# A change to a kernel

A Trainium2 kernel in raw Bass for eight cores. Each change is traced through the code before it is run; then its result is given, and at the end why.

## The inputs

From the reference program:

~~~python
D_MODEL = 1024
BATCH = 8
SEQ = 4096
DEPTH = 1
PLE_DIM = 256
D_FF = 2816
D_MIX = D_MODEL
CHUNK = 128
GM_HEADS = 4
GM_HEAD_DIM = 128
GM_WIDTH = GM_HEADS * GM_HEAD_DIM
SB_HEADS = 8
SB_HEAD_DIM = 64
SB_WIDTH = SB_HEADS * SB_HEAD_DIM
SB_BLOCK = 128
MIX_IN_WIDTH = 2 * GM_WIDTH + 3 * SB_WIDTH
EPS = 1e-6
kernel_name = "hybrid_gmlp_stickbreaking_macaron_block"
def setup_inputs(seed: int = 0) -> dict:
    key = jax.random.key(seed)
    ks = jax.random.split(key, 18)
    f32 = jnp.float32
    def nrm(k, shape, fan_in):
        return jax.random.normal(k, shape, f32) * (fan_in ** -0.5)
    def gain(k, shape):
        return jnp.ones(shape, f32) + 0.05 * jax.random.normal(k, shape, f32)
    return {
        "x": jax.random.normal(ks[0], (BATCH, SEQ, D_MODEL), f32),
        "p": jax.random.normal(ks[1], (DEPTH, BATCH, SEQ, PLE_DIM), f32),
        "ffn1_norm": gain(ks[2], (DEPTH, D_MODEL)),
        "ffn1_w_in": nrm(ks[3], (DEPTH, D_MODEL, 2 * D_FF), D_MODEL),
        "ffn1_w_out": nrm(ks[4], (DEPTH, D_FF, D_MODEL), D_FF),
        "mix_norm": gain(ks[5], (DEPTH, D_MODEL)),
        "w_mix_in": nrm(ks[6], (DEPTH, D_MODEL, MIX_IN_WIDTH), D_MODEL),
        "gmlp_v_norm": gain(ks[7], (DEPTH, GM_WIDTH)),
        "gmlp_w_s": nrm(ks[8], (DEPTH, GM_HEADS, CHUNK, CHUNK), CHUNK),
        "gmlp_b": jnp.ones((DEPTH, GM_HEADS, CHUNK), f32) + 0.1 * jax.random.normal(ks[9], (DEPTH, GM_HEADS, CHUNK), f32),
        "w_mix_out": nrm(ks[10], (DEPTH, D_MIX, D_MODEL), D_MIX),
        "ffn2_norm": gain(ks[11], (DEPTH, D_MODEL)),
        "ffn2_w_in": nrm(ks[12], (DEPTH, D_MODEL, 2 * D_FF), D_MODEL),
        "ffn2_w_out": nrm(ks[13], (DEPTH, D_FF, D_MODEL), D_FF),
        "ple_norm": gain(ks[14], (DEPTH, D_MODEL)),
        "ple_w_gate": nrm(ks[15], (DEPTH, D_MODEL, D_MODEL), D_MODEL),
        "ple_w_proj": nrm(ks[16], (DEPTH, PLE_DIM, D_MODEL), PLE_DIM),
        "final_norm": gain(ks[17], (D_MODEL,)),
    }
~~~

## The kernel

This version passes the check below. Parts that the changes do not touch are left out, as marked.

~~~python
import numpy as np
import concourse.bass as bass
import concourse.mybir as mybir
from concourse.bass_utils import run_bass_kernel_spmd
F32 = mybir.dt.float32
BF16 = mybir.dt.bfloat16
AF = mybir.ActivationFunctionType
ALU = mybir.AluOpType
D = 1024
DFF = 2816
NFF = DFF // 128
# ... lines 12 to 22 stand in the diff
    __slots__ = ("name", "w", "r")
    def __init__(self, name):
        self.name = name
        self.w = None
        self.r = {}
class Op:
    __slots__ = ("eng", "seq", "fn", "waits", "needed", "dma", "val")
class Sched:
    def __init__(self):
        self.q = {e: [] for e in ENGS}
        self.ncomp = {e: 0 for e in ENGS}
        self.obs = {e: {} for e in ENGS}
        self.dma_cnt = {}
    def op(self, eng, fn, reads=(), writes=(), dma=None, extra=()):
        o = Op()
        o.eng = eng
        o.fn = fn
        o.dma = dma
        o.needed = False
        o.val = 0
        waits = {}
        obs = self.obs[eng]
        def need(p):
            if p.dma is None:
                key = p.eng
                if p.eng == eng and eng == "pe" and dma is None:
                    return
            else:
                key = "dma:" + p.dma
# ... lines 52 to 69 left out
        o.waits = list(waits.values())
        if dma is None:
# ... lines 72 to 74 left out
        else:
            self.dma_cnt[dma] = self.dma_cnt.get(dma, 0) + 1
            o.seq = self.dma_cnt[dma]
            key = "dma:" + dma
# ... lines 79 to 85 left out
        self.q[eng].append(o)
        return o
    def emit(self, nc, block):
        sems = {e: nc.alloc_semaphore("s_" + e) for e in ENGS}
        dsems = {c: nc.alloc_semaphore("d_" + c) for c in self.dma_cnt}
        for e in ENGS:
            v = 0
            for o in self.q[e]:
                if o.dma is None and o.needed:
                    v += 1
                    o.val = v
        def runner(ename):
            def f(eng):
                for o in self.q[ename]:
                    for p in o.waits:
                        if p.dma is None:
                            eng.wait_ge(sems[p.eng], p.val)
                        else:
                            eng.wait_ge(dsems[p.dma], 16 * p.seq)
                    ins = o.fn(eng)
                    if o.dma is not None:
                        ins.then_inc(dsems[o.dma], 16)
                    elif o.needed:
# ... lines 109 to 114 left out
        block.sync(runner("sp"))
class Buf:
    __slots__ = ("ap", "res", "chan")
    def __init__(self, ap, res, chan=None):
        self.ap = ap
        self.res = res if isinstance(res, list) else [res]
        self.chan = chan
def f_mm(out, lhsT, rhs, start, stop, skip=False):
    if skip:
        return lambda e: e.matmul(out, lhsT, rhs, start=start, stop=stop, skip_group_check=True)
    return lambda e: e.matmul(out, lhsT, rhs, start=start, stop=stop)
def f_act(out, in_, func, bias=None, scale=None, accum_out=None):
    kw = {}
    if bias is not None:
        kw["bias"] = bias
    if scale is not None:
        kw["scale"] = scale
    if accum_out is not None:
        kw["accum_out"] = accum_out
    return lambda e: e.activation(out, in_, func, **kw)
def f_copy(out, in_):
    return lambda e: e.tensor_copy(out, in_)
def f_acopy(out, in_):
    return lambda e: e.activation(out, in_, AF.Copy)
def f_tt(out, in0, in1, op):
    return lambda e: e.tensor_tensor(out, in0, in1, op)
def f_ts(out, in0, s1, s2, op0, op1=None):
    if op1 is None:
        return lambda e: e.tensor_scalar(out, in0, s1, None, op0)
    return lambda e: e.tensor_scalar(out, in0, s1, s2, op0, op1)
def f_stt(out, in0, scalar, in1, op0, op1):
    return lambda e: e.scalar_tensor_tensor(out, in0, scalar, in1, op0, op1)
# ... lines 147 to 150 left out
def f_memset(ap, v):
    return lambda e: e.memset(ap, v)
def f_dma(out, in_):
    return lambda e: e.dma_start(out=out, in_=in_)
def tile_unit_order():
    order = []
    for fi in (0, 1):
        pass
    def ffn_units(fi):
        u = []
        for c in range(NFF):
            u.append(("in", fi, c, 0))
            u.append(("in", fi, c, 1))
        for j in range(8):
            for piece in range(3):
                u.append(("out", fi, j, piece))
        return u
    order += ffn_units(0)
    for oc in range(4):
        order.append(("mi_u", oc))
    for kp in range(4):
        order.append(("mi_gv", kp))
    for qc in range(4):
        order.append(("mi_q", qc))
    for kc in range(4):
        order.append(("mi_k", kc))
    for kp in range(4):
        order.append(("mi_v", kp))
    for j in range(8):
        order.append(("mo", j))
    order += ffn_units(1)
    for j in range(8):
        if j % 4 == 0:
            order.append(("pp", j // 4))
        order.append(("pg", j))
    return order
def unit_cols(u):
    if u[0] == "out":
        return (min(u[3] * 8 + 8, NFF) - u[3] * 8) * 128
    return 1024
def build(NT, interleave_on=True):
    nc = bass.Bass("TRN2", target_bir_lowering=False)
    S_TOK = NT * T
    def din(name, shape):
        return nc.dram_tensor(name, shape, F32, kind="ExternalInput").ap()
    order = tile_unit_order()
    NU = len(order)
# ... lines 198 to 200 left out
    wpk_d = din("wpk", [NU, 128, 1024])
# ... lines 202 to 205 left out
    outT_d = nc.dram_tensor("outT", [D, S_TOK], F32, kind="ExternalOutput").ap()
    uidx = {u: i for i, u in enumerate(order)}
    wscr = nc.dram_tensor("wscr", [NU, 128, 1024], BF16).ap()
    hscr = nc.dram_tensor("hscr", [NT, D, T], F32).ap()
    kvscr = nc.dram_tensor("kvscr", [NT, 128, 4096], BF16).ap()
    off = [(nc.sbuf_base + 63) // 64 * 64]
    top = nc.sbuf_top
    def salloc(name, shape, dtype, at=None):
        esz = 4 if dtype == F32 else 2
        n = 1
        for s in shape[1:]:
            n *= s
        nbytes = n * esz
        if at is None:
            o = off[0]
            off[0] += (nbytes + 63) // 64 * 64
            assert off[0] <= top, "SBUF overflow %d > %d" % (off[0], top)
        else:
            o = at
        return nc.alloc_sbuf_tensor_at(name, shape, dtype, offset=o), o
    scanm, _ = salloc("scanm", [128, 640], BF16)
    ones_bf, _ = salloc("ones_bf", [128, 128], BF16)
    ones_bf = ones_bf[:, :]
    g32, _ = salloc("g32", [128, 40], F32)
    gvg, _ = salloc("gvg", [128, 512], F32)
    bbc, _ = salloc("bbc", [128, 4, 128], F32)
    wsT, _ = salloc("wsT", [128, 4, 128], BF16)
    ssq, _ = salloc("ssq", [128, 4], F32)
    rs1, _ = salloc("rs1", [128, 4], F32)
    junk, _ = salloc("junk", [128, 4], F32)
# ... lines 236 to 248 stand in the diff
    ring = [salloc("ring%d" % i, [128, 1024], BF16)[0] for i in range(RING)]
# ... lines 250 to 256 stand in the diff
    guT = salloc("guT", [128, 4, T], BF16, at=scr_off)[0]
    guT_res = [scr_res[i] for i in range(4)]
    gvn = salloc("gvn", [128, 4, T], BF16, at=scr_off + 4096)[0]
    gvn_res = [scr_res[4 + i] for i in range(4)]
    print("SBUF used %d of %d" % (off[0], top))
    zp = [nc.alloc_psum_tensor("zp%d" % i, [128, 1024], F32) for i in range(2)]
    hbank = [nc.alloc_psum_tensor("bank%d" % i, [128, 512], F32) for i in range(4, 8)]
    banks = [zp[0][:, 0:512], zp[0][:, 512:1024], zp[1][:, 0:512], zp[1][:, 512:1024]] + [b[:, :] for b in hbank]
    bank_res = [Res("bank%d" % i) for i in range(8)]
    R_const = Res("const")
# ... lines 267 to 274 stand in the diff
    hscr_res = [[Res("hscr%d_%d" % (t, g)) for g in range(4)] for t in range(NT)]
    P_res = [Res("P%d" % i) for i in range(NP)]
    A_res = [Res("A%d" % i) for i in range(NA)]
# ... lines 278 to 285 stand in the diff
    ring_res = [Res("ring%d" % i) for i in range(RING)]
    ssq_res = Res("ssq")
    rs1_res = Res("rs1")
# ... lines 289 to 296 stand in the diff
    class DryRing:
        def __init__(self):
            self.stream = []
# ... lines 300 to 307 stand in the diff
            def __init__(self, ids):
                self.ids = ids
                self.i = 0
            def next(self):
                b = self.ids[self.i % len(self.ids)]
                self.i += 1
                return Buf(banks[b], bank_res[b])
# ... lines 315 to 327 stand in the diff
            else:
                S.op(eng, f_copy(out, in_), reads=reads, writes=writes)
        S.op("sp", f_dma(cst[:, :], cst_d[:, :]), writes=scr_res[0:4], dma="c0")
        S.op("sp", f_dma(g32[:, :], norms_d[:, :]), writes=[R_g], dma="c1")
# ... lines 332 to 341 stand in the diff
        S.op("dve", f_ts(gvg[:, :], gvg[:, :], float(np.sqrt(512.0)), None, ALU.mult), reads=[misc_res], writes=[misc_res])
        for h in range(4):
            S.op("dve", f_tt(wsT[:, h, :], wsm[:, h, :], cst[:, 0:128], ALU.mult), reads=scr_res[0:6], writes=[misc_res])
        rr_i = [0]
        def square(hb, k):
            S.op("act", f_act(sqb[k][:, :], hTb[hb][:, k, :], AF.Square), reads=[hT_resb[hb][k]], writes=[sq_res[k]])
        def warm_ln():
            S.op("act", f_act(junk[:, 0:1], biasc[:, 2:3], AF.Ln), reads=[R_const], writes=[junk_res])
        def norm_scale(bp):
            ssb = bp.next()
            r = rr_i[0] % 2
            rr_i[0] += 1
            for k in range(8):
                S.op("pe", f_mm(ssb.ap, ones_bf, sqb[k][:, :], k == 0, k == 7), reads=[sq_res[k], R_const], writes=ssb.res)
            S.op("act", f_act(rrb[r][:, :], ssb.ap, AF.Ln, bias=biasc[:, 0:1]), reads=ssb.res + [R_const], writes=[rr_res[r]])
            S.op("act", f_act(rrb[r][:, :], rrb[r][:, :], AF.Exp, scale=-0.5), reads=[rr_res[r]], writes=[rr_res[r]])
            return r
        def norm_apply(ni, hb, k, r, out, out_res):
            S.op("dve", f_stt(out, hTb[hb][:, k, :], g32[:, ni * 8 + k:ni * 8 + k + 1], rrb[r][:, :], ALU.mult, ALU.mult),
                 reads=[hT_resb[hb][k], rr_res[r], R_g], writes=[out_res])
        def norm(ni, hb, bp, r=None):
            if r is None:
                r = norm_scale(bp)
            for k in range(8):
                norm_apply(ni, hb, k, r, xnT[:, k, :], xnT_res[k])
        def proj_group(us, src, src_res, bp):
            ws = [rg.get(u) for u in us]
            bks = [bp.next() for _ in us]
            for k in range(8):
                for w, bk in zip(ws, bks):
                    S.op("pe", f_mm(bk.ap, w.ap[:, k * 128:(k + 1) * 128], src[:, k, :], k == 0, k == 7),
                         reads=w.res + [src_res[k]], writes=bk.res)
# ... lines 374 to 381 left out
        def proj8(w, src, src_res, bank):
            for k in range(8):
                S.op("pe", f_mm(bank.ap, w.ap[:, k * 128:(k + 1) * 128], src[:, k, :], k == 0, k == 7),
                     reads=w.res + [src_res[k]], writes=bank.res)
        def ffn_gen(fi, ni, hb, bp, r=None):
            hT = hTb[hb]
            hT_res = hT_resb[hb]
            norm(ni, hb, bp, r)
            yield
            first = proj_group([("in", fi, 0, 0), ("in", fi, 0, 1), ("in", fi, 1, 0)], xnT, xnT_res, bp)
            yield
            for c in range(NFF):
                if c == 0:
                    bg, bu = first[0], first[1]
                else:
                    if c == 1:
                        bg = first[2]
                    else:
                        wg = rg.get(("in", fi, c, 0))
                        bg = bp.next()
                        proj8(wg, xnT, xnT_res, bg)
                        yield
                    wu = rg.get(("in", fi, c, 1))
                    bu = bp.next()
                    proj8(wu, xnT, xnT_res, bu)
                i = c % 2
                ef = efb[i][:, :]
# ... lines 409 to 415 stand in the diff
                step_pending()
            for j in range(8):
                by = bp.next()
                for piece in range(3):
                    w = rg.get(("out", fi, j, piece))
                    c0 = piece * 8
                    c1 = min(c0 + 8, NFF)
                    for c in range(c0, c1):
                        ci = c - c0
                        S.op("pe", f_mm(by.ap, w.ap[:, ci * 128:(ci + 1) * 128], hid[:, c, :], c == 0, c == NFF - 1),
                             reads=w.res + [scr_res[c]], writes=by.res)
                    if piece < 2:
                        yield
                S.op("dve", f_stt(hT[:, j, :], by.ap, 0.5, hT[:, j, :], ALU.mult, ALU.add), reads=by.res + [hT_res[j]], writes=[hT_res[j]])
                if j == 7:
                    warm_ln()
# ... lines 432 to 472 stand in the diff
                for k in range(8):
# ... lines 474 to 503 stand in the diff
                for k in range(8):
# ... lines 505 to 511 stand in the diff
                bk = bp.next()
# ... lines 513 to 523 stand in the diff
            avb = Buf(banks[4], bank_res[4])
            kvs = {}
            kvn = [0]
            old = [m for m in range(NI) if items[m][1] < ti]
            def kv_load(q):
                if q >= len(old):
                    return
                m = old[q]
                hp, c = items[m]
                i = q % NKV
                S.op("sp", f_dma(kvb[i][:, :], kvscr[c, :, hp * 1024:(hp + 1) * 1024]), reads=[kvscr_res[c]], writes=[kvb_res[i]], dma="kv%d" % i)
                kvs[m] = (kvb[i][:, :], [kvb_res[i]])
            for m in range(NI):
                if items[m][1] == ti:
                    kvs[m] = (kvcur[:, items[m][0], :], [kvcur_res[items[m][0]]])
            for q in range(NKV):
                kv_load(q)
            nextq = [NKV]
            def width(n):
                m, b = divmod(n, 4)
                return (b + 1) * 128 if items[m][1] == ti else T
            def carry(n):
                m, b = divmod(n, 4)
                i = n % NP
                if items[m][1] == ti:
                    S.op("act", f_acopy(Pb[i][:, :, T:T + 1], biasc[:, 2:4].unsqueeze(2)), reads=[R_const], writes=[P_res[i]])
                else:
                    w0 = T - width(n - 4)
                    j = (n - 4) % NP
                    S.op("act", f_acopy(Pb[i][:, :, T:T + 1], Pb[j][:, :, w0:w0 + 1]), reads=[P_res[j]], writes=[P_res[i]])
            def s1(n):
                m, b = divmod(n, 4)
                hp, c = items[m]
# ... lines 557 to 560 left out
                for h in range(2):
                    S.op("pe", f_mm(z[:, h * T + w0:(h + 1) * T], qT[h * 64:(h + 1) * 64, hp, b * 128:(b + 1) * 128],
                                    kv[h * 64:(h + 1) * 64, 0:T - w0], True, True),
                         reads=kvr + [qT_res[hp]], writes=[zr[h]])
                zz = z[:, :].rearrange("p (h c) -> p h c", h=2)[:, :, w0:T]
                S.op("act", f_act(zz, zz, AF.Sigmoid, scale=-1.0), reads=zr, writes=zr)
            def s2(n):
# ... lines 568 to 572 left out
                for h in range(2):
# ... lines 574 to 577 left out
                    S.op("dve", f_scan(P[:, h, w0:T][:, ::-1], z[:, h * T + w0:(h + 1) * T][:, ::-1], mk[:, ::-1],
                                       P[:, h, T:T + 1], ALU.mult, ALU.max),
                         reads=[bank_res[2 * (n % 2) + h], P_res[i], R_const], writes=[P_res[i]])
                S.op("pool", f_tt(Ab[n % NA][:, :, 0:T - w0], P[:, :, w0 + 1:T + 1], P[:, :, w0:T], ALU.subtract),
                     reads=[P_res[i]], writes=[A_res[n % NA]])
            def s3(n):
                m, b = divmod(n, 4)
                w = width(n)
                A = Ab[n % NA]
                AT = ATb[m % 2]
                if w == T:
                    S.op("sp", f_dmat(AT[:, :, b * 128:(b + 1) * 128], A[:, :, :].rearrange("p h c -> p (h c)")),
                         reads=[A_res[n % NA]], writes=[AT_res[m % 2][b]], dma="t%d0" % (n % NA))
                else:
                    for h in range(2):
                        S.op("sp", f_dmat(AT[:, 4 * h:4 * h + b + 1, b * 128:(b + 1) * 128], A[:, h, 0:w]),
                             reads=[A_res[n % NA]], writes=[AT_res[m % 2][b]], dma="t%d%d" % (n % NA, h))
            def s4(m):
                hp, c = items[m]
                kv, kvr = kvs[m]
                AT = ATb[m % 2]
                for j in range(4):
                    t0 = j * 128 if c == ti else 0
                    for h in range(2):
                        S.op("pe", f_mm(avb.ap[h * 64:(h + 1) * 64, t0:T], kv[:, 512 + j * 128 + h * 64:512 + j * 128 + (h + 1) * 64],
# ... lines 603 to 609 stand in the diff
            for n in range(N + 9):
                if n == 0:
                    for q in range(2):
                        carry(q)
                if n < N:
                    s1(n)
                if n + 2 < N:
                    carry(n + 2)
                if 0 <= n - 1 < N:
                    s2(n - 1)
                if 0 <= n - 3 < N:
                    s3(n - 3)
                if n >= 8 and n % 4 == 0 and (n - 8) // 4 < NI:
# ... lines 623 to 635 stand in the diff
        def load_p(ti):
            for kk in range(2):
                S.op("sp", f_dma(stp[kk][:, :], pT_d[kk * 128:(kk + 1) * 128, ti * T:(ti + 1) * T]), writes=[stp_res[kk]], dma="p%d" % kk)
        def ple_gen(hb, bp, after):
            hT = hTb[hb]
            hT_res = hT_resb[hb]
            norm(3, hb, bp)
            yield
            first = proj_group([("pg", 0), ("pg", 1)], xnT, xnT_res, bp)
            yield
            for j in range(8):
                if j < 2:
                    bg = first[j]
                else:
                    wgt = rg.get(("pg", j))
                    bg = bp.next()
                    proj8(wgt, xnT, xnT_res, bg)
                    yield
                if j % 4 == 0:
                    w = rg.get(("pp", j // 4))
                bpj = bp.next()
                for kk in range(2):
                    c0 = kk * 512 + (j % 4) * 128
                    S.op("pe", f_mm(bpj.ap, w.ap[:, c0:c0 + 128], pT[:, kk, :], kk == 0, kk == 1), reads=w.res + [pT_res[kk]], writes=bpj.res)
                ef = efb[j % 2][:, :]
                er = [ef_res[j % 2]]
                S.op("act", f_act(ef, bg.ap, AF.Sigmoid), reads=bg.res, writes=er)
                S.op("dve", f_tt(ef, ef, bpj.ap, ALU.mult), reads=er + bpj.res, writes=er)
                S.op("pool", f_tt(hT[:, j, :], hT[:, j, :], ef, ALU.add), reads=er + [hT_res[j]], writes=[hT_res[j]])
                if after is not None and j < 4:
                    square(after, 2 * j)
                    square(after, 2 * j + 1)
                if after is not None and j == 5:
                    pre_r.append(norm_scale(bp))
                yield
        pre_r = []
        out_ops = []
        def final_gen(ti, hb, bp):
            for k in range(8):
                square(hb, k)
                if k % 2:
                    yield
            yield
            r = norm_scale(bp)
            yield
            for g in range(4):
                for k in (2 * g, 2 * g + 1):
                    norm_apply(4, hb, k, r, hTb[hb][:, k, :], hT_resb[hb][k])
                o = S.op("sp", f_dma(outT_d[g * 256:(g + 1) * 256, ti * T:(ti + 1) * T].rearrange("(k p) t -> p k t", p=128),
                                     hTb[hb][:, 2 * g:2 * g + 2, :]), reads=[hT_resb[hb][2 * g], hT_resb[hb][2 * g + 1]], dma="o%d" % g)
                out_ops.append(o)
                yield
        def back_gen(ti, hb, bp, after, r=None):
            load_p(ti)
            for _ in ffn_gen(1, 2, hb, bp, r):
                yield
            for kk in range(2):
                emit_copy("pool", pT[:, kk, :], stp[kk][:, :], [stp_res[kk]], [pT_res[kk]])
            for _ in ple_gen(hb, bp, after):
                yield
            pending.append(final_gen(ti, hb, bp))
        def interleave(key, ga, gb):
            if dry:
                na = run(ga)
                nb = run(gb)
# ... lines 701 to 707 stand in the diff
                while done_b < target:
                    next(gb)
# ... lines 710 to 768 stand in the diff
            S.op("sp", lambda e: e.nop(), extra=out_ops[-4:])
    dr = DryRing()
    program(DrySched(), dr, True)
    stream = dr.stream
    seen = set()
    first_occ = []
# ... lines 775 to 800 stand in the diff
            self.consumed += 1
            lim = min(idx + RING - 4, len(stream))
            while self.loaded < lim:
                L = self.loaded
                uu = stream[L]
                ui = uidx[uu]
# ... lines 807 to 825 stand in the diff
            sl = idx % RING
            return Buf(ring[sl], ring_res[sl])
    program(S, Ring(), False)
    with nc.Block() as block:
        S.emit(nc, block)
    return nc
_CACHE = {}
def _consts():
    c = np.zeros((128, 768), np.float32)
    i = np.arange(128)
    c[:, 0:128] = np.where(i[:, None] <= i[None, :], 1.0, 0.0)
    c[:, 640:768] = np.where(i[None, :] >= i[:, None], 1.0, 0.0)
    return c
def _pack(w):
    order = tile_unit_order()
    pk = np.zeros((len(order), 128, 1024), np.float32)
    byk = lambda a, c0, n: a.reshape(a.shape[0] // 128, 128, a.shape[1])[:, :, c0:c0 + n].transpose(1, 0, 2)
    for i, u in enumerate(order):
        kind = u[0]
        if kind == "in":
            v = byk(w["w_in"][u[1]], u[3] * DFF + u[2] * 128, 128)
        elif kind == "out":
            v = byk(w["w_out"][u[1]], u[2] * 128, 128)[:, u[3] * 8:u[3] * 8 + 8]
        elif kind in ("mi_u", "mi_q", "mi_k"):
            v = byk(w["mi"], {"mi_u": 0, "mi_q": 1024, "mi_k": 1536}[kind] + u[1] * 128, 128)
        elif kind in ("mi_gv", "mi_v"):
            v = byk(w["mi"], {"mi_gv": 512, "mi_v": 2048}[kind], 512)[:, 2 * u[1]:2 * u[1] + 2]
        elif kind == "mo":
            v = byk(w["mo"], u[1] * 128, 128)
        elif kind == "pg":
# ... lines 856 to 860 left out
def make_in_maps(inputs, NT, cores):
    f = lambda a: np.ascontiguousarray(np.asarray(a, dtype=np.float32))
    S_TOK = NT * T
    norms = np.concatenate([
# ... lines 865 to 885 left out
    x = np.asarray(inputs["x"])
    p = np.asarray(inputs["p"])
    maps = []
    for b in cores:
# ... lines 890 to 892 left out
        maps.append(m)
    return maps
def kernel(**inputs):
    NT = 8
    if NT not in _CACHE:
        _CACHE[NT] = build(NT)
    nc = _CACHE[NT]
    in_maps = make_in_maps(inputs, NT, list(range(8)))
    res = run_bass_kernel_spmd(nc, in_maps, core_ids=list(range(8)))
    out = np.stack([np.ascontiguousarray(np.asarray(r["outT"], dtype=np.float32).T) for r in res.results], axis=0)
    return out
~~~

## The check

Each version is built for the chip and then run in the instruction-level simulator with its race detector on. The run must end, and the outputs must be finite and agree with the reference within bounds. A version can fail by a data race, a semaphore race, a deadlock, NaN or inf, wrong values, a read of memory that it has not written, or a refusal by the build. The simulator fills memory that was never written with NaN and refuses most reads of bytes that still belong to an earlier tile.

## Change 1, to the kernel above

~~~diff
--- before.py
+++ after.py
@@ -12,11 +12,9 @@
 T = 512
 EPS = 1e-6
 RING = 12
-NF = 3
 NP = 4
 NA = 3
 NKV = 3
-DELAY = 1
 EARLY = 0.94
 ENGS = ("pe", "act", "dve", "pool", "sp")
 class Res:
@@ -236,13 +234,15 @@
     biasc, _ = salloc("biasc", [128, 4], F32)
     kvcur, _ = salloc("kvcur", [128, 4, 1024], BF16)
     kvb = [salloc("kvb%d" % i, [128, 1024], BF16)[0] for i in range(NKV)]
-    qT, _ = salloc("qT", [128, 4, T], BF16)
+    qTb = [salloc("qT%d" % i, [128, 4, T], BF16)[0] for i in range(2)]
     hTb = [salloc("hT%d" % i, [128, 8, T], F32)[0] for i in range(3)]
     xnT, _ = salloc("xnT", [128, 8, T], BF16)
-    mixedT, _ = salloc("mixedT", [128, 8, T], BF16)
+    gmo = [salloc("gmo%d" % i, [128, 4, T], BF16)[0] for i in range(2)]
+    sbo, _ = salloc("sbo", [128, 4, T], BF16)
     pT, _ = salloc("pT", [128, 2, T], BF16)
     hid, scr_off = salloc("hid", [128, NFF, T], BF16)
     efb = [salloc("ef%d" % i, [128, T], F32)[0] for i in range(2)]
+    upb = [salloc("up%d" % i, [128, T], F32)[0] for i in range(2)]
     sqb = [salloc("sq%d" % i, [128, T], BF16)[0] for i in range(8)]
     rrb = [salloc("rr%d" % i, [128, T], F32)[0] for i in range(2)]
     stp = [salloc("stp%d" % i, [128, T], F32)[0] for i in range(2)]
@@ -250,7 +250,6 @@
     Pb = [salloc("P%d" % i, [128, 2, T + 1], F32)[0] for i in range(NP)]
     Ab = [salloc("A%d" % i, [128, 2, T], BF16)[0] for i in range(NA)]
     ATb = [salloc("AT%d" % i, [128, 8, T], BF16)[0] for i in range(2)]
-    fst_t = [salloc("fst%d" % i, [128, 1024], F32)[0] for i in range(NF)]
     cst = salloc("cst", [128, 768], F32, at=scr_off)[0]
     wsm = salloc("wsm", [128, 4, 128], F32, at=scr_off + 4096)[0]
     scr_res = [Res("scr%d" % i) for i in range(NFF)]
@@ -267,8 +266,9 @@
     R_g = Res("g32")
     hT_resb = [[Res("hT%d_%d" % (i, k)) for k in range(8)] for i in range(3)]
     xnT_res = [Res("xnT%d" % k) for k in range(8)]
-    mixedT_res = [Res("mixedT%d" % k) for k in range(8)]
-    qT_res = [Res("qT%d" % k) for k in range(4)]
+    gmo_res = [[Res("gmo%d_%d" % (i, k)) for k in range(4)] for i in range(2)]
+    sbo_res = [Res("sbo%d" % k) for k in range(4)]
+    qTb_res = [[Res("qT%d_%d" % (i, k)) for k in range(4)] for i in range(2)]
     kvcur_res = [Res("kvcur%d" % k) for k in range(4)]
     kvb_res = [Res("kvb%d" % k) for k in range(NKV)]
     kvscr_res = [Res("kvscr%d" % t) for t in range(NT)]
@@ -278,8 +278,7 @@
     AT_res = [[Res("AT%d_%d" % (i, b)) for b in range(4)] for i in range(2)]
     pT_res = [Res("pT%d" % k) for k in range(2)]
     ef_res = [Res("ef%d" % i) for i in range(2)]
-    gvt = efb[0]
-    gvt_res = ef_res[0]
+    up_res = [Res("up%d" % i) for i in range(2)]
     sq_res = [Res("sq%d" % i) for i in range(8)]
     rr_res = [Res("rr%d" % i) for i in range(2)]
     stp_res = [Res("stp%d" % i) for i in range(2)]
@@ -289,8 +288,6 @@
     junk_res = Res("junk")
     misc_res = Res("misc")
     wscr_res = [Res("wscr%d" % i) for i in range(NU)]
-    fst = [(fst_t[i], [Res("fst%d" % i)]) for i in range(NF)]
-    cast_eng = ("dve", "pool", "act")
     class DrySched:
         def op(self, *a, **k):
             return None
@@ -300,8 +297,6 @@
         def get(self, u):
             self.stream.append(u)
             return Buf(ring[0], ring_res[0])
-        def prime(self):
-            pass
     counts = {}
     def program(S, rg, dry):
         class BankPool:
@@ -315,13 +310,6 @@
         allbanks = BankPool(list(range(8)))
         pools = {}
         pools["side"] = BankPool([5, 6, 7])
-        evac_i = [0]
-        mode = {"inter": False}
-        def evac_eng():
-            evac_i[0] += 1
-            if mode["inter"]:
-                return "dve"
-            return "act" if evac_i[0] % 2 else "dve"
         def emit_copy(eng, out, in_, reads, writes):
             if eng == "act":
                 S.op("act", f_acopy(out, in_), reads=reads, writes=writes)
@@ -332,10 +320,9 @@
         S.op("sp", f_dma(gvg[:, :], gvn_d.partition_broadcast(128)), writes=[misc_res], dma="c2")
         S.op("sp", f_dma(bbc[:, :, :].rearrange("p h t -> p (h t)"), gb_d.partition_broadcast(128)), writes=[misc_res], dma="c3")
         S.op("sp", f_dma(wsm[:, :, :], gws_d[:, :, :]), writes=scr_res[4:6], dma="c4")
-        rg.prime()
         S.op("dve", f_memset(ones_bf, 1.0), writes=[R_const])
         S.op("dve", f_memset(biasc[:, 0:1], 1024.0 * EPS), writes=[R_const])
-        S.op("dve", f_memset(biasc[:, 1:2], 512.0 * EPS), writes=[R_const])
+        S.op("dve", f_memset(biasc[:, 1:2], 2048.0 * EPS), writes=[R_const])
         S.op("dve", f_memset(biasc[:, 2:4], 1.0), writes=[R_const])
         S.op("dve", f_copy(scanm[:, :], cst[:, 128:768]), reads=scr_res[0:4], writes=[R_const])
         S.op("dve", f_ts(g32[:, :], g32[:, :], 32.0, None, ALU.mult), reads=[R_g], writes=[R_g])
@@ -409,7 +396,8 @@
                 er = [ef_res[i]]
                 S.op("act", f_act(ef, bg.ap, AF.Sigmoid), reads=bg.res, writes=er)
                 S.op("dve", f_tt(ef, ef, bg.ap, ALU.mult), reads=er + bg.res, writes=er)
-                S.op("dve", f_tt(hid[:, c, :], ef, bu.ap, ALU.mult), reads=er + bu.res, writes=[scr_res[c]])
+                S.op("act", f_acopy(upb[i][:, :], bu.ap), reads=bu.res, writes=[up_res[i]])
+                S.op("pool", f_tt(hid[:, c, :], ef, upb[i][:, :], ALU.mult), reads=er + [up_res[i]], writes=[scr_res[c]])
                 step_pending()
                 yield
             while pending:
@@ -432,41 +420,49 @@
                 square(hb, j)
                 if j < 7:
                     yield
+        def hbuf(t):
+            return 0 if t == 0 else 1 if t % 2 else 2
         def load_x(ti):
-            hb = ti % 2
+            hb = hbuf(ti)
             for g in range(4):
                 S.op("sp", f_dma(hTb[hb][:, 2 * g:2 * g + 2, :],
                                  xT_d[g * 256:(g + 1) * 256, ti * T:(ti + 1) * T].rearrange("(k p) t -> p k t", p=128)),
-                     writes=[hT_resb[hb][2 * g], hT_resb[hb][2 * g + 1]], dma="x%d" % g)
+                     writes=[hT_resb[hb][2 * g], hT_resb[hb][2 * g + 1]], dma="x%d_%d" % (hb, g))
         def h_pieces(ti, g):
             return hscr[ti, g * 256:(g + 1) * 256, :].rearrange("(k p) t -> p k t", p=128)
         def spill_h(ti):
-            hb = ti % 2
+            hb = hbuf(ti)
             for g in range(4):
                 S.op("sp", f_dma(h_pieces(ti, g), hTb[hb][:, 2 * g:2 * g + 2, :]),
-                     reads=[hT_resb[hb][2 * g], hT_resb[hb][2 * g + 1]], writes=[hscr_res[ti][g]], dma="hs%d" % g)
+                     reads=[hT_resb[hb][2 * g], hT_resb[hb][2 * g + 1]], writes=[hscr_res[ti][g]], dma="hs%d_%d" % (hb, g))
         def load_h(ti, hb):
             for g in range(4):
                 S.op("sp", f_dma(hTb[hb][:, 2 * g:2 * g + 2, :], h_pieces(ti, g)), reads=[hscr_res[ti][g]],
-                     writes=[hT_resb[hb][2 * g], hT_resb[hb][2 * g + 1]], dma="hl%d" % g)
+                     writes=[hT_resb[hb][2 * g], hT_resb[hb][2 * g + 1]], dma="hl%d_%d" % (hb, g))
         def front_gen(ti, bp, r=None):
-            for _ in ffn_gen(0, 0, ti % 2, bp, r):
-                yield
-            norm(1, ti % 2, bp)
+            for _ in ffn_gen(0, 0, hbuf(ti), bp, r):
+                yield
+            norm(1, hbuf(ti), bp)
             yield
         def run(gen):
             n = 0
             for _ in gen:
                 n += 1
             return n
-        def mix_front(ti, nxt):
-            hb = ti % 2
-            bp = allbanks
+        def gelu2(out, bk, i, writes):
+            ef = efb[i][:, :]
+            er = [ef_res[i]]
+            S.op("act", f_act(ef, bk.ap, AF.Erf, scale=float(np.sqrt(0.5))), reads=bk.res, writes=er)
+            S.op("dve", f_stt(out, ef, 1.0, bk.ap, ALU.add, ALU.mult), reads=er + bk.res, writes=writes)
+        def mix_front_gen(ti, nxt, bp):
+            qT = qTb[ti % 2]
+            qT_res = qTb_res[ti % 2]
             for oc in range(4):
                 w = rg.get(("mi_u", oc))
                 bk = bp.next()
                 proj8(w, xnT, xnT_res, bk)
-                S.op("act", f_act(guT[:, oc, :], bk.ap, AF.Gelu), reads=bk.res, writes=[guT_res[oc]])
+                gelu2(guT[:, oc, :], bk, oc % 2, [guT_res[oc]])
+                yield
             wv = [rg.get(("mi_gv", kp)) for kp in range(4)]
             for tb in range(4):
                 bk = bp.next()
@@ -474,30 +470,31 @@
                     w = wv[k // 2]
                     S.op("pe", f_mm(bk.ap, xnT[:, k, tb * 128:(tb + 1) * 128], w.ap[:, (k % 2) * 512:(k % 2 + 1) * 512], k == 0, k == 7),
                          reads=w.res + [xnT_res[k]], writes=bk.res)
-                S.op("act", f_act(gvn[:, tb, :], bk.ap, AF.Gelu), reads=bk.res, writes=[gvn_res[tb]])
-                S.op("act", f_act(efb[1][:, :], gvn[:, tb, :], AF.Square, accum_out=ssq[:, tb:tb + 1]),
-                     reads=[gvn_res[tb]], writes=[ef_res[1], ssq_res])
-            S.op("act", f_act(rs1[:, 0:4], ssq[:, 0:4], AF.Ln, bias=biasc[:, 1:2]), reads=[ssq_res, R_const], writes=[rs1_res])
-            S.op("act", f_act(rs1[:, 0:4], rs1[:, 0:4], AF.Exp, scale=-0.5), reads=[rs1_res], writes=[rs1_res])
-            for tb in range(4):
-                S.op("dve", f_stt(gvn[:, tb, :], gvn[:, tb, :], rs1[:, tb:tb + 1], gvg[:, :], ALU.mult, ALU.mult),
-                     reads=[gvn_res[tb], rs1_res, misc_res], writes=[gvn_res[tb]])
+                gelu2(gvn[:, tb, :], bk, tb % 2, [gvn_res[tb]])
+                S.op("act", f_act(efb[tb % 2][:, :], gvn[:, tb, :], AF.Square, accum_out=ssq[:, tb:tb + 1]),
+                     reads=[gvn_res[tb]], writes=[ef_res[tb % 2], ssq_res])
+                yield
             for qc in range(4):
                 w = rg.get(("mi_q", qc))
                 bk = bp.next()
                 proj8(w, xnT, xnT_res, bk)
-                if qc % 2:
-                    S.op("act", f_act(qT[:, qc, :], bk.ap, AF.Copy, scale=0.125), reads=bk.res, writes=[qT_res[qc]])
-                else:
-                    S.op("dve", f_ts(qT[:, qc, :], bk.ap, 0.125, None, ALU.mult), reads=bk.res, writes=[qT_res[qc]])
+                S.op("act", f_act(qT[:, qc, :], bk.ap, AF.Copy, scale=0.125), reads=bk.res, writes=[qT_res[qc]])
+                square(nxt, 2 * qc)
+                square(nxt, 2 * qc + 1)
+                yield
+            S.op("act", f_act(rs1[:, 0:4], ssq[:, 0:4], AF.Ln, bias=biasc[:, 1:2]), reads=[ssq_res, R_const], writes=[rs1_res])
+            S.op("act", f_act(rs1[:, 0:4], rs1[:, 0:4], AF.Exp, scale=-0.5), reads=[rs1_res], writes=[rs1_res])
+            pre_r.append(norm_scale(bp))
+            for tb in range(4):
+                S.op("dve", f_stt(gvn[:, tb, :], gvn[:, tb, :], rs1[:, tb:tb + 1], gvg[:, :], ALU.mult, ALU.mult),
+                     reads=[gvn_res[tb], rs1_res, misc_res], writes=[gvn_res[tb]])
+            yield
             for kc in range(4):
                 w = rg.get(("mi_k", kc))
                 bk = bp.next()
                 proj8(w, xnT, xnT_res, bk)
-                emit_copy(evac_eng(), kvcur[:, kc, 0:512], bk.ap, bk.res, [kvcur_res[kc]])
-            for k in range(8):
-                square(nxt, k)
-            pre_r.append(norm_scale(bp))
+                emit_copy("act", kvcur[:, kc, 0:512], bk.ap, bk.res, [kvcur_res[kc]])
+                yield
             wv = [rg.get(("mi_v", kp)) for kp in range(4)]
             for tb in range(4):
                 bk = bp.next()
@@ -505,7 +502,8 @@
                     w = wv[k // 2]
                     S.op("pe", f_mm(bk.ap, xnT[:, k, tb * 128:(tb + 1) * 128], w.ap[:, (k % 2) * 512:(k % 2 + 1) * 512], k == 0, k == 7),
                          reads=w.res + [xnT_res[k]], writes=bk.res)
-                emit_copy(evac_eng(), kvcur[:, :, 512 + tb * 128:640 + tb * 128], bk.ap.rearrange("p (h d) -> p h d", h=4), bk.res, kvcur_res)
+                emit_copy("act", kvcur[:, :, 512 + tb * 128:640 + tb * 128], bk.ap.rearrange("p (h d) -> p h d", h=4), bk.res, kvcur_res)
+                yield
             if ti + 1 < NT:
                 S.op("sp", f_dma(kvscr[ti, :, :], kvcur[:, :, :].rearrange("p h c -> p (h c)")), reads=kvcur_res, writes=[kvscr_res[ti]], dma="ks")
             for h in range(4):
@@ -513,11 +511,16 @@
                 for tb in range(4):
                     S.op("pe", f_mm(bk.ap[:, tb * 128:(tb + 1) * 128], gvn[:, tb, h * 128:(h + 1) * 128], wsT[:, h, :], tb == 0, tb == 3),
                          reads=[gvn_res[tb], misc_res], writes=bk.res)
-                for tb in range(4):
-                    S.op("dve", f_tt(gvt[:, tb * 128:(tb + 1) * 128], bk.ap[:, tb * 128:(tb + 1) * 128], bbc[:, h, :], ALU.add),
-                         reads=bk.res + [misc_res], writes=[gvt_res])
-                S.op("dve", f_tt(mixedT[:, h, :], gvt[:, :], guT[:, h, :], ALU.mult), reads=[gvt_res, guT_res[h]], writes=[mixedT_res[h]])
+                ef = efb[h % 2]
+                S.op("dve", f_tt(ef[:, :].rearrange("p (b t) -> p b t", b=4), bk.ap.rearrange("p (b t) -> p b t", b=4),
+                                 bbc[:, h:h + 1, :].broadcast_to([128, 4, 128]), ALU.add),
+                     reads=bk.res + [misc_res], writes=[ef_res[h % 2]])
+                S.op("dve", f_stt(gmo[ti % 2][:, h, :], ef[:, :], 0.5, guT[:, h, :], ALU.mult, ALU.mult),
+                     reads=[ef_res[h % 2], guT_res[h]], writes=[gmo_res[ti % 2][h]])
+                yield
         def attention_gen(ti):
+            qT = qTb[ti % 2]
+            qT_res = qTb_res[ti % 2]
             items = [(hp, c) for hp in range(4) for c in range(ti, -1, -1)]
             NI = len(items)
             N = 4 * NI
@@ -603,7 +606,7 @@
                                         AT[:, 4 * h + j, t0:T], c == ti and j == 0, c == 0 and j == 3, skip=True),
                              reads=kvr + AT_res[m % 2], writes=avb.res)
                 if c == 0:
-                    S.op("dve", f_copy(mixedT[:, 4 + hp, :], avb.ap), reads=avb.res, writes=[mixedT_res[4 + hp]])
+                    S.op("dve", f_copy(sbo[:, hp, :], avb.ap), reads=avb.res, writes=[sbo_res[hp]])
                 if c < ti:
                     kv_load(nextq[0])
                     nextq[0] += 1
@@ -623,13 +626,16 @@
                     s4((n - 8) // 4)
                 yield
         def mix_out(ti):
-            hb = ti % 2
+            hb = hbuf(ti)
             hT = hTb[hb]
             hT_res = hT_resb[hb]
             for j in range(8):
                 w = rg.get(("mo", j))
                 bk = allbanks.next()
-                proj8(w, mixedT, mixedT_res, bk)
+                for k in range(8):
+                    src = gmo[ti % 2][:, k, :] if k < 4 else sbo[:, k - 4, :]
+                    res = gmo_res[ti % 2][k] if k < 4 else sbo_res[k - 4]
+                    S.op("pe", f_mm(bk.ap, w.ap[:, k * 128:(k + 1) * 128], src, k == 0, k == 7), reads=w.res + [res], writes=bk.res)
                 S.op("dve", f_tt(hT[:, j, :], bk.ap, hT[:, j, :], ALU.add), reads=bk.res + [hT_res[j]], writes=[hT_res[j]])
             if ti + 1 < NT:
                 spill_h(ti)
@@ -701,7 +707,6 @@
                 counts[key] = (na, nb)
                 return
             na, nb = counts[key]
-            mode["inter"] = True
             done_b = 0
             for i, _ in enumerate(ga):
                 target = int((i + 1) * nb * EARLY / na)
@@ -710,59 +715,57 @@
                     done_b += 1
             for _ in gb:
                 pass
-            mode["inter"] = False
         stages = []
         for ti in range(NT):
             st = []
             if ti + 1 < NT:
-                if ti - 1 - DELAY >= 0:
-                    st.append(("B", ti - 1 - DELAY, 2))
-                st.append(("F", ti + 1, (ti + 1) % 2))
+                if ti >= 2:
+                    st.append(("B", ti - 2, 0))
+                st.append(("F", ti + 1, hbuf(ti + 1)))
             else:
-                for b in range(NT - 2 - DELAY, NT - 1):
-                    if b >= 0:
-                        st.append(("B", b, 2 if not DELAY or b == NT - 3 else NT % 2))
+                st.append(("B", NT - 3, 0))
+                st.append(("B", NT - 2, hbuf(NT - 2)))
             stages.append(st)
-        stages.append([("B", NT - 1, (NT - 1) % 2)])
         side = pools["side"]
-        def dense_gen(st):
+        def load_stage(stage):
+            kind, t, hb = stage
+            if kind == "F":
+                load_x(t)
+            else:
+                load_h(t, hb)
+        def dense_gen(ti):
+            st = stages[ti]
             for i, (kind, t, hb) in enumerate(st):
                 if kind == "F":
                     for _ in front_gen(t, side, pre_r.pop()):
                         yield
                 else:
+                    after = None
                     if i + 1 < len(st):
                         after = st[i + 1][2]
-                        if st[i + 1][0] == "F":
-                            load_x(st[i + 1][1])
-                    else:
-                        after = None
+                        load_stage(st[i + 1])
                     for _ in back_gen(t, hb, side, after, pre_r.pop()):
                         yield
+            if ti + 1 < NT:
+                load_stage(stages[ti + 1][0])
+                for _ in mix_front_gen(ti + 1, stages[ti + 1][0][2], side):
+                    yield
             while pending:
                 step_pending()
                 yield
-        def prepare(st):
-            kind, t, hb = st[0]
-            if kind == "F":
-                load_x(t)
-            elif hb == 2:
-                load_h(t, hb)
-            if len(st) > 1 and kind == "B" and st[1][0] == "B":
-                load_h(st[1][1], st[1][2])
         load_x(0)
         for k in range(8):
             square(0, k)
+        load_x(1)
         run(front_gen(0, allbanks))
+        run(mix_front_gen(0, hbuf(1), allbanks))
         for ti in range(NT):
-            st = stages[ti]
-            prepare(st)
-            mix_front(ti, st[0][2])
-            interleave(("a", ti), attention_gen(ti), dense_gen(st))
+            interleave(("a", ti), attention_gen(ti), dense_gen(ti))
             mix_out(ti)
+        last = hbuf(NT - 1)
         for k in range(8):
-            square((NT - 1) % 2, k)
-        run(back_gen(NT - 1, (NT - 1) % 2, allbanks, None))
+            square(last, k)
+        run(back_gen(NT - 1, last, allbanks, None))
         while pending:
             step_pending()
         if not dry:
@@ -775,26 +778,11 @@
     for u in stream:
         first_occ.append(u not in seen)
         seen.add(u)
-    conv_list = [L for L in range(len(stream)) if first_occ[L]]
-    conv_pos = {L: i for i, L in enumerate(conv_list)}
     S = Sched()
     class Ring:
         def __init__(self):
             self.consumed = 0
             self.loaded = 0
-            self.f32_loaded = 0
-        def f32_load(self):
-            i = self.f32_loaded
-            if i >= len(conv_list):
-                return
-            uu = stream[conv_list[i]]
-            ncols = unit_cols(uu)
-            ft, fres = fst[i % NF]
-            S.op("sp", f_dma(ft[:, 0:ncols], wpk_d[uidx[uu], :, 0:ncols]), writes=fres, dma="f%d" % (i % NF))
-            self.f32_loaded += 1
-        def prime(self):
-            for _ in range(NF):
-                self.f32_load()
         def get(self, u):
             idx = self.consumed
             assert stream[idx] == u, (stream[idx], u)
@@ -807,19 +795,9 @@
                 ncols = unit_cols(uu)
                 sl = L % RING
                 if first_occ[L]:
-                    i = conv_pos[L]
-                    while self.f32_loaded < i + 1:
-                        self.f32_load()
-                    ft, fres = fst[i % NF]
-                    ce = cast_eng[i % 3]
-                    if ce == "act":
-                        S.op("act", f_acopy(ring[sl][:, 0:ncols], ft[:, 0:ncols]), reads=fres, writes=[ring_res[sl]])
-                    else:
-                        S.op(ce, f_copy(ring[sl][:, 0:ncols], ft[:, 0:ncols]), reads=fres, writes=[ring_res[sl]])
+                    S.op("pool", f_dma(ring[sl][:, 0:ncols], wpk_d[ui, :, 0:ncols]), writes=[ring_res[sl]], dma="g%d" % sl)
                     if NT > 1:
                         S.op("sp", f_dma(wscr[ui, :, 0:ncols], ring[sl][:, 0:ncols]), reads=[ring_res[sl]], writes=[wscr_res[ui]], dma="w%d" % sl)
-                    while self.f32_loaded < min(i + 1 + NF, len(conv_list)):
-                        self.f32_load()
                 else:
                     S.op("sp", f_dma(ring[sl][:, 0:ncols], wscr[ui, :, 0:ncols]), reads=[wscr_res[ui]], writes=[ring_res[sl]], dma="w%d" % sl)
                 self.loaded += 1
~~~

### Trace

1. The diff in order.
   - Constants: `NF` and `DELAY` go.
   - SBUF: `qTb` doubles `qT`, `gmo` (two) and `sbo` replace `mixedT`, `upb` (two) is added, `fst_t` goes. Resources follow.
   - `evac_eng`, `mode`, `cast_eng`, `prime` and `f32_load` go.
   - `biasc[:, 1:2]` becomes 2048·EPS.
   - FFN: ACT copies `bu` into `upb`, Pool makes `hid`.
   - `hbuf` replaces `ti % 2`; the x, hs and hl channels become per buffer.
   - `mix_front` becomes a generator with `gelu2` (Erf), reordered and run on `side` banks beside the previous attention.
   - `mix_out` reads `gmo`/`sbo`.
   - `stages`, `dense_gen` and the main loop are rewritten.
   - Ring: first loads are Pool DMAs from `wpk_d` into bf16 slots on channel `g%d`.

2. Space, per partition. Removed: `fst_t` 3×4096 = 12288 and `mixedT` 8192, together 20480. Added: second `qT` 4096, `gmo` 8192, `sbo` 4096, `upb` 4096, together 20480. All are multiples of 64, so the total is unchanged and the assert in `salloc` gives the same answer as before.

3. Is the Pool DMA legal? `S.op("pool", f_dma(ring[sl][:, 0:ncols], wpk_d[ui, :, 0:ncols]), ...)` casts fp32 to bf16. The Trainium skill's DMA page ties casts to GpSimd-issued DMAs, and this one is. The spill to `wscr` is bf16 to bf16 on SP. Slot order: the g DMA writes `ring_res`, PE and the w DMA read it, and the next writer needs both. So one g DMA per slot is in flight at a time, and likewise one w DMA.

4. Ring depth: `mi_gv` holds four units. With the fourth at index a+3, loads reach `lim` = a+3+8 = a+11 exclusive, so slots a..a+10 of 12 are distinct. Only `dense_gen` and `mix_out` call `rg.get`; attention does not, so dry order equals real order.

5. New FFN tail: `f_acopy(upb[i], bu.ap)` reads PSUM on ACT. The Pool product reads `ef` and `upb`, both SBUF, so GpSimd touches no PSUM. `up_res` and `ef_res` carry the reuse two trips later.

6. Scale of the new gelu: `(erf(x/√2)+1)·x` is 2·gelu. `gvn` is 2v, so `ssq` is 4·Σv², the bias is 4·512·EPS, and rsqrt halves back exactly. `gmo` multiplies `guT` by 0.5. In `gelu2` the DVE op has one PSUM tensor, `bk.ap`, and one SBUF tensor. The Square's throwaway output goes to `efb[tb % 2]`, after the DVE read through `ef_res`. The bias add broadcasts `bbc[:, h:h+1, :]` over four blocks, the same sum as the old loop.

7. Does `mix_front_gen(ti+1)` overwrite `kvcur` while attention of tile ti still needs it? It is single, and `kvs[m]` points into it for `c == ti`. The scheduler would order a misplaced write before the read, giving wrong values, so program order decides.
   - Dense yields: FFN 2 + 42 + 23 = 67, with norm 68. `mix_front_gen` yields 4+4+4+1 = 13 before the first k copy, 25 in all.
   - ti=0: nb = 93, na = 25. The first `kvcur` write is the 82nd resume; `int((i+1)*93*0.94/25)` reaches 82 at i=23. The last own read is `s4(3)` at n=20.
   - ti=2: B adds 67+16 = 83, nb = 176, first write at resume 165, na = 57. Reaching 165 needs i+1 ≥ 56.9, so i=56. The last own read is m=9, n=44.
   - ti=6: na = 121, last own read m=21, n=92; the write needs about 0.997 of the steps.
   Every write is emitted after the reads, and `kvcur_res` then orders the engines.

8. Other overlaps with attention. `qT` alternates by parity. `gmo[(ti+1) % 2]` is written while `gmo[ti % 2]` waits for `mix_out(ti)`. `sbo` is written by attention and read by `mix_out` before the next attention. `guT`/`gvn` alias `hid` chunks 0..7 with shared `scr_res`; the FFN that uses `hid` ends before the mix front, and the next FFN starts in the next interleave. Attention banks are 0..4 and `side` is 5, 6, 7, so they are disjoint.

9. Residual buffers.
   - Start: x0 in 0, x1 in 1. `mix_front_gen(0, 1)` squares buffer 1, already loaded.
   - ti=0: F(1) in 1, then `load_x(2)` into 2; `mix_out(0)` spills buffer 0.
   - ti=1: F(2) in 2, then `load_h(0, 0)` after that spill; `mix_out(1)` spills 1.
   - ti=2: `load_x(3)` into 1, B(0) in 0, F(3) in 1, then `load_h(1, 0)`. Is tile 0's final output still to come from buffer 0? `pending` drains in F(3)'s FFN (`while pending`), before that load, and `hT_resb` orders the DMAs.
   - ti=6: B(4) in 0, F(7) in 1, while tile 6 sits in 2.
   - ti=7: B(5) in 0, `load_h(6, 2)` after tile 6's spill, tile 7 in 1. Then B(7) in `last` = 1.
   No live tile is overwritten.

10. `pre_r`: each `mix_front_gen` appends one, popped by the first stage of the next `dense_gen`; `ple_gen` with `after` appends one, popped by the second. B(7) recomputes. Does a final's `norm_scale` recycle `rrb[r]` before use? `norm` applies r before the c loop that steps `pending`, so no. Squares of `nxt` follow norm(1)'s use of `sqb`, and no final runs between them and `norm_scale`.

11. Semaphores: x 12, hs 12, hl 8, g 12, w 12, and 26 others come to 82, below the 256 on the core, of which some are reserved. Can a wait be met by the wrong DMA? On x, hs and hl each channel serves one buffer part, whose next use waits for the earlier one. On `o%d`, `load_h(.., 0)` waits for the earlier output before another is emitted; the final three tiles may overlap, but the closing nop waits for the full count only.

12. Deadlock: each wait names an op earlier in the one program order, and each queue follows that order. Pool DMAs waiting for slots therefore wait only on older work. The scheduler's bookkeeping lines are left out.

13. Forecast: no fault stands in the printed lines. The riskiest access is the early write of `kvcur` beside attention; the `target` line with `EARLY` closes it, since the write falls well after n = 12(ti+1)+8. What remains uncertain is builder acceptance of `AF.Erf` and `broadcast_to`, and the unprinted scheduler lines. A pass is expected.

Verdict before the run: it passes the check (chance of passing: 83 in 100).

### Result

The version passed the check.

## Why change 1 passed

A near version failed with a semaphore race:

~~~text
SemaphoreRace: Activation (I-19168) waits for semaphore $110 d_x0 >= 16, which can be met by SP (I-34204) (incremented it to 16) and also by SP (I-34208) (incremented it to 32): on hardware the wait may pass after either.
~~~

From that version to this one:

~~~diff
--- before.py
+++ after.py
@@ -428,5 +428,5 @@
                 S.op("sp", f_dma(hTb[hb][:, 2 * g:2 * g + 2, :],
                                  xT_d[g * 256:(g + 1) * 256, ti * T:(ti + 1) * T].rearrange("(k p) t -> p k t", p=128)),
-                     writes=[hT_resb[hb][2 * g], hT_resb[hb][2 * g + 1]], dma="x%d" % g)
+                     writes=[hT_resb[hb][2 * g], hT_resb[hb][2 * g + 1]], dma="x%d_%d" % (hb, g))
         def h_pieces(ti, g):
             return hscr[ti, g * 256:(g + 1) * 256, :].rearrange("(k p) t -> p k t", p=128)
@@ -435,9 +435,9 @@
             for g in range(4):
                 S.op("sp", f_dma(h_pieces(ti, g), hTb[hb][:, 2 * g:2 * g + 2, :]),
-                     reads=[hT_resb[hb][2 * g], hT_resb[hb][2 * g + 1]], writes=[hscr_res[ti][g]], dma="hs%d" % g)
+                     reads=[hT_resb[hb][2 * g], hT_resb[hb][2 * g + 1]], writes=[hscr_res[ti][g]], dma="hs%d_%d" % (hb, g))
         def load_h(ti, hb):
             for g in range(4):
                 S.op("sp", f_dma(hTb[hb][:, 2 * g:2 * g + 2, :], h_pieces(ti, g)), reads=[hscr_res[ti][g]],
-                     writes=[hT_resb[hb][2 * g], hT_resb[hb][2 * g + 1]], dma="hl%d" % g)
+                     writes=[hT_resb[hb][2 * g], hT_resb[hb][2 * g + 1]], dma="hl%d_%d" % (hb, g))
         def front_gen(ti, bp, r=None):
             for _ in ffn_gen(0, 0, hbuf(ti), bp, r):
~~~

The place most likely to break was the start of the new main loop. `load_x(0)` is followed by `load_x(1)` before `run(front_gen(0, allbanks))`, so two x loads per part g can be in flight. They fill different buffers (`hbuf` gives 0 and 1), so no resource orders one behind the other.

The near version put both on `dma="x%d" % g`. Its message shows the result: ACT waits for `d_x0 >= 16`, and SP's increments to 16 and to 32 can both meet it. Only `load_x` uses that channel, so its first two counts, 16 and 32, are the part-0 loads of tiles 0 and 1. The ACT instruction is likely the first `square(0, k)`; the message does not name it.

The line that keeps this version right is `dma="x%d_%d" % (hb, g)`. A channel then serves one part of one buffer, and its next load writes the same `hT_resb` entries, so it waits for that buffer's earlier accesses. `hs` and `hl` got the same naming; whether those two alone would race is not run.

The rule comes from the message, and the DMA page of the Trainium skill agrees: two DMAs in flight on one semaphore can fill each other's count, so where a wait is for the first one's count, each in-flight slot needs its own. In the old kernel the load of the next x, in `prepare` or from tile 3 on in `dense_gen`, was emitted only after the previous tile's front.

On a chip. No chip run of this version is shown, and a pass in the simulator leaves that open.

The trace in hindsight. The forecast was right. Step 11 decided it: "each channel serves one buffer part, whose next use waits for the earlier one".

Step 3, "So one g DMA per slot is in flight at a time", holds through `ring_res`.

Step 11, "the final three tiles may overlap": final outputs of tiles 5, 6 and 7 leave from buffers 0, 2 and 1 on the shared `o%d`. No reload follows, so the shown waits leave only the closing nop, which takes each channel's last count; the pass settles that doubt for the checker only.

Step 11's "26 others" recounts from the printed lines: c 5, kv 3, ks 1, t 6, p 2, o 4 and one semaphore for each of the five entries of `ENGS`. Step 12 rests on left-out scheduler lines. The pass settles the doubts about `AF.Erf` and `broadcast_to`. Step 4's "Only `dense_gen` and `mix_out` call `rg.get`" is true only of the main loop: the direct runs of `front_gen(0, ...)`, `mix_front_gen(0, ...)` and the last `back_gen` call it too. Nothing is interleaved with those runs, so the step's conclusion stands.

To carry over. When a change lets loads into different buffers be in flight together, check that each buffer part has its own DMA semaphore, because a wait for the first load's count can otherwise be met by the second's increments.
